# A change to a kernel

A Trainium2 kernel in Tile. Each change is traced through the code before it is run; then its result is given, and at the end why.

## The inputs

From the reference program:

~~~python
D_MODEL = 1024
BATCH = 1
SEQ = 256
DEPTH = 1
HEAD_DIM = 64
N_Q_HEADS = 8
N_KV_HEADS = 2
Q_REP = N_Q_HEADS // N_KV_HEADS
ATTN_WIDTH = N_Q_HEADS * HEAD_DIM
KV_WIDTH = N_KV_HEADS * HEAD_DIM
WINDOW = 128
ATTN_BLOCK = 128
N_GMLP_GROUPS = 8
GMLP_WIDTH = D_MODEL - ATTN_WIDTH
GMLP_GROUP_DIM = GMLP_WIDTH // N_GMLP_GROUPS
CHUNK = 128
MIX_WIDTH = ATTN_WIDTH + GMLP_WIDTH
IN_WIDTH = ATTN_WIDTH + 2 * KV_WIDTH + 2 * GMLP_WIDTH
N_EXPERTS = 32
TOP_K = 4
D_FF = D_MODEL
SWIGLU_LIMIT = 7.0
SWIGLU_ALPHA = 1.702
MOE_BLOCK = 128
LN_EPS = 1e-5
DEEPNORM_ALPHA = (2.0 * DEPTH) ** 0.25
DEEPNORM_BETA = (8.0 * DEPTH) ** -0.25
NEG_INF = -1e30
RWKV_HEADS = 8
RWKV_WIDTH = RWKV_HEADS * HEAD_DIM
MOBA_HEADS = 8
MOBA_WIDTH = MOBA_HEADS * HEAD_DIM
DECAY_LORA = 64
AAA_LORA = 64
GATE_LORA = 160
MOBA_BLOCK = 256
MOBA_TOPK = 3
Q_CHUNK = 64
ROT_DIM = HEAD_DIM // 4
ROPE_THETA = 500000.0
D_FF_2 = 2816
CONV_WIDTH = 3
NORM_EPS = 1e-6
GN_EPS = 64e-5
N_BRANCH = 2
def setup_inputs(seed=0):
    out = dict(first_inputs(seed))
    for name, value in second_inputs(seed + 1).items():
        if name != "x":
            out[name + "_2"] = value
    return out
def setup_inputs(seed=0):
    import zlib
    import numpy as np
    out = dict(_drawn_inputs(seed))
    spreads = {}
    factors = {'b_in': 3.254,
     'sinks': 8.0,
     'ln_v_g': 5.522,
     'ln_v_b': 8.0,
     'b_spatial': 3.985,
     'b_router': 3.525,
     'b_gate': 8.0,
     'b_up': 8.0,
     'b_down': 4.965,
     'norm1_g_2': 4.241,
     'w_decay_up_2': 8.0,
     'aaa_bias_2': 4.257,
     'rwkv_k_k_2': 35.88,
     'rwkv_k_a_2': 3.127,
     'rwkv_ln_g_2': 64.0,
     'rwkv_ln_b_2': 63.68,
     'q_norm_g_2': 22.34,
     'k_norm_g_2': 79.735,
     'norm2_g_2': 14.282,
     'ffn_conv_b_2': 22.184}
    for name, (base, spread) in spreads.items():
        noise = np.random.default_rng([zlib.crc32(name.encode()), seed]).standard_normal(out[name].shape)
        drawn = base * np.exp(spread * noise) if base else spread * noise
        out[name] = jnp.asarray(drawn.astype(out[name].dtype))
    for name, factor in factors.items():
        out[name] = (out[name] * factor).astype(out[name].dtype)
    return out
~~~

## The kernel

This version passes the check below. Parts that the changes do not touch are left out, as marked.

~~~python
import math
from contextlib import ExitStack
import numpy as np
import concourse.bacc as bacc
import concourse.bass as bass
import concourse.tile as tile
from concourse import bass_utils, mybir
from concourse._compat import with_exitstack
from concourse.masks import make_identity
F32 = mybir.dt.float32
F32R = mybir.dt.float32r
BF = mybir.dt.bfloat16
# ... lines 13 to 52 left out
class Net:
# ... lines 54 to 58 left out
        self.after = {}
# ... lines 60 to 166 left out
    def front(self, fctx):
# ... lines 168 to 249 left out
        self.after = {0: after_kv, 2: after_q, 4: after_g, 7: after_wo}
# ... lines 251 to 350 left out
            S.activation(st[:, 2], st[:, 2], AF.Exp)
        def normalise(i):
            t, cs = groups[i]
            n, nk = len(cs), 128 * (t + 1)
            sb, st = P[i], ST[i]
            V.tensor_tensor(st[:, 3], st[:, 3], st[:, 2], op=OP.add)
            V.reciprocal(st[:, 3], st[:, 3])
            for s in range(2):
                (G if s else V).tensor_tensor(sb[:, s], sb[:, s], st[:, 3, s, :, None].to_broadcast([128, n, nk]),
                                              op=OP.mult)
        def trp(i):
            t, cs = groups[i]
            n = len(cs)
            for s in range(2):
                pt = bank("s", [128, n, t + 1, 128])
                for j in range(n):
                    for b in range(t + 1):
                        self.tr(pt[:, j, b, :], P[i][:, s, j, b * 128:(b + 1) * 128])
                (S.copy if s else V.tensor_copy)(P[i][:, s], pt.rearrange("p j b q -> p j (b q)"))
        def pv(i, dst):
            t, cs = groups[i]
            n = len(cs)
            po = bank("mm", [128, n, 128])
            for j, c in enumerate(cs):
                for b in range(t + 1):
                    for s in range(2):
                        self.mm(po[64 * s:64 * s + 64, j, :], v[:, b, 64 * (c // 2):64 * (c // 2) + 64],
                                P[i][:, s, j, b * 128:(b + 1) * 128], start=b == 0, stop=b == t)
            evict_parts([x[:, cs[0]:cs[-1] + 1, t * 128:(t + 1) * 128] for x in dst], po)
        gx = carve(2, 1024, (NT, 512))
        uT = carve(3, 1024, (4, T))
        def gate_half(pg, i):
            w = self.parts("g")
            for kk in range(2):
                k = 2 * i + kk
                for t in range(NT):
                    self.product(pg[t], [x[:, k, t * 128:(t + 1) * 128] for x in xp], [x[:, kk, :] for x in w],
                                 k == 0, k == KC - 1)
            freed()
        def u_chunk(c):
            S.activation(uT[:, c, :], channels("u"), AF.Gelu_apprx_tanh, bias=bqs[:, 6 + c:7 + c])
        for i in range(3):
            scores(i)
        r = self.h
        for t in range(NT):
            for n in range(2):
                ns = slice(n * 512, (n + 1) * 512)
                V.scalar_tensor_tensor(r[:, t, ns], self.x[:, t, ns], ALPHA, L["bout"][:, ns], op0=OP.mult, op1=OP.add)
        p = bank("s", [128, 4, 128])
        for gg in range(8):
            self.mm(p[64 * (gg % 2):64 * (gg % 2) + 64, gg // 2, :], self.ones[:, 0:64], wT[:, gg, :])
        for c in range(4):
            V.scalar_tensor_tensor(L["bsb"][:, c], p[:, c], bqs[:, 30 + c:31 + c], L["bsb"][:, c], op0=OP.mult, op1=OP.add)
        pg = [bank("mm", [128, 512]) for _ in range(NT)]
        gate_half(pg, 0)
        normalise(0)
        gate_half(pg, 1)
        normalise(1)
        normalise(2)
        gate_half(pg, 2)
        gate_half(pg, 3)
        trp(0)
        for t in range(NT):
            V.tensor_tensor(gx[:, t], pg[t], L["bg"], op=OP.add)
            S.activation(gx[:, t], gx[:, t], AF.Gelu_apprx_tanh)
        g = gx.rearrange("p t (g d) -> p (t g) d", g=8)
        st = fp.tile([128, 16, 6], F32, name="gst")
        mv = fp.tile([128, 16, 2], F32, name="gmv")
        for j in range(16):
            V.bn_stats(st[:, j, :], g[:, j, :])
        for j in range(16):
            V.bn_aggr(mv[:, j, :], st[:, j, :])
        u_chunk(0)
        trp(1)
        trp(2)
        rs = self.rsqrt(fp, mv[:, :, 1], 16, add=1e-5)
        nb = fp.tile([128, 8], F32, name="gnb")
        V.scalar_tensor_tensor(nb, mv[:, 8:16, 0], -1.0, rs[:, 8:16], op0=OP.mult, op1=OP.mult)
        gt = g[:, 0:8]
        V.tensor_tensor(gt, gt, mv[:, 0:8, 0:1].to_broadcast([128, 8, 64]), op=OP.subtract)
# ... lines 431 to 439 stand in the diff
        through("c1")
        for c0 in (0, 2):
            p = bank("s", [128, 2, NT, 128])
            for c in range(2):
                for t in range(NT):
                    for s in range(2):
                        gg = 2 * (c0 + c) + s
                        self.mm(p[64 * s:64 * s + 64, c, t, :], gx[:, t, 64 * gg:64 * gg + 64], wT[:, gg, :])
            d = carve(0, 256 * c0, (2, NT, 128))
            uv = uT[:, c0:c0 + 2, :]
            for c in range(2):
                V.scalar_tensor_tensor(d[:, c], p[:, c], bqs[:, 26 + c0 + c:27 + c0 + c],
                                       L["bsb"][:, c0 + c, None, :].to_broadcast([128, NT, 128]), op0=OP.mult, op1=OP.add)
            V.tensor_tensor(uv, uv, d.rearrange("p c t s -> p c (t s)"), op=OP.mult)
            evict_parts([x[:, 4 + c0:6 + c0, :] for x in xp], uv)
        through("c0", "c2", "c3", "c4")
        wr = L["wr"]
        wrg = fp.tile([128, KC, NE], F32, name="wrg")
        V.tensor_tensor(wrg, wr, bqs[:, 18:26, None].to_broadcast([128, KC, NE]), op=OP.mult)
        lst = [f2.tile([128, 4, 6], F32, tag="lst", name=self.nm("lst")) for _ in range(NT)]
        pe, le, pl = {}, {}, {}
        def by_experts(key, w, rhs, n, ks=range(KC)):
            if key not in pe:
                pe[key] = bank("s", [128, n])
            for k in ks:
                j = k % 4
                self.mm(pe[key][32 * j:32 * j + 32, :], w[:, k, :], rhs(k), start=k < 4, stop=k >= 4)
            return pe[key]
        cb = fp.tile([128, 2, NE], F32, name="cb")
        hT = fp.tile([128, KC, T], F32, name="hT")
        def evict(t, n, p, q=0, w=512):
            rr = r[:, t, n * 512 + q:n * 512 + q + w]
            V.tensor_tensor(rr, rr, p, op=OP.add)
            for x in range(0, w, 256):
                V.bn_stats(lst[t][:, 2 * n + (q + x) // 256, :], rr[:, x:x + 256])
        def turned(t, c0, n):
            p = bank("s", [128, n, 128])
            for c in range(n):
                self.tr(p[:, c, :], r[:, t, (c0 + c) * 128:(c0 + c + 1) * 128])
            S.copy(hT[:, c0:c0 + n, t * 128:(t + 1) * 128], p)
        def routed(t, c0, n):
            by_experts(t, wrg, lambda k: hT[:, k, t * 128:(t + 1) * 128], 128, range(c0, c0 + n))
            if c0 + n == KC:
                le[t] = f2.tile([128, 128], F32, tag="le", name=self.nm("le"))
                S.copy(le[t], pe[t])
        def logits(t):
            pl[t] = bank("s", [128, NE])
            self.mm(pl[t], le[t], ist)
        def norm(t):
            mv = f2.tile([128, 2], F32, tag="lmv", name=self.nm("lmv"))
            nm = f2.tile([128, 2], F32, tag="lnm", name=self.nm("lnm"))
            V.bn_aggr(mv, lst[t])
            V.tensor_scalar(nm[:, 0:1], mv[:, 0:1], -1.0, None, op0=OP.mult)
            return self.rsqrt(f2, mv[:, 1:2], 1, add=1e-5), nm
        def router(t):
            p, (rs, nm) = pl[t], fac[t]
            q = f2.tile([128, NE], F32, tag="lq", name=self.nm("lq"))
            V.scalar_tensor_tensor(q, cb[:, 1], nm[:, 0:1], p, op0=OP.mult, op1=OP.add)
            V.scalar_tensor_tensor(self.lg[:, t, :], q, rs, cb[:, 0], op0=OP.mult, op1=OP.add)
            V.max(self.top[:, t, :], self.lg[:, t, :])
            V.tensor_tensor(nm[:, 1:2], nm[:, 0:1], rs, op=OP.mult)
        def spread(t):
            rs, nm = fac[t]
            S.activation(self.by_chunks(self.x[:, t, :]), self.by_rows(r[:, t, :]), AF.Identity, scale=rs, bias=nm[:, 1:2])
        def out_half(p, ts, i, w, cs=slice(0, 512)):
            for kk in range(2):
                k = 2 * i + kk
                for t in ts:
                    self.product(p[t], [x[:, k, t * 128:(t + 1) * 128] for x in xp],
                                 [x[:, kk, cs] for x in w], k == 0, k == KC - 1)
        bf, bp = L["bf"], fp.tile([128, 3, 512], BF, name="bp")
        po = [bank("mm", [128, 512]) for _ in range(NT)]
        for i in range(4):
            out_half(po, range(NT), i, self.parts("wo0"))
            freed()
            if i < 3:
                S.copy(bp[:, i], bf)
                if i < 2:
                    V.tensor_tensor(bf, bf, bp[:, i], op=OP.subtract)
            if i == 1:
# ... lines 520 to 1117 left out
    def stream(self):
# ... lines 1119 to 1128 left out
        for key, c0, n in (("lora", 1536, 288), ("k", 512, 512), ("r", 0, 512), ("v", 1024, 512),
                           ("mq", 1824, 512), ("mk", 2336, 512), ("mv", 2848, 512),
# ... lines 1131 to 1211 left out
    def mixer2(self, tctx):
# ... lines 1213 to 1220 left out
            return ps.tile(shape, F32, tag=tag, bufs=BUFS[tag], name=self.nm(tag))
        def pjb(shape):
            return bank("pj", shape)
        omu = mp.tile([128, 15], F32, name="omu")
        mu = self.vcol("rwkv_mu_2", 0, 15)
        G.tensor_scalar(omu, mu, -1.0, 1.0, op0=OP.mult, op1=OP.add)
        oka = mp.tile([128, 4], F32, name="oka")
        G.tensor_scalar(oka, self.vcol("rwkv_k_a_2", 0, 4), -1.0, 1.0, op0=OP.mult, op1=OP.add)
        brk = mp.tile([128, 4, 2], F32, name="brk")
        for p in range(4):
            G.tensor_scalar(brk[:, p, :], self.bones, self.vcol("rwkv_r_k_2", p), None, op0=OP.mult)
        selp = mp.tile([8, 8, 64], F32, tag="X", name="selp")
        G.tensor_copy(selp, self.ident[0:8, 0:8, None].to_broadcast([8, 8, 64]))
        def big(tag, shape=(4, T)):
            return mp.tile([128, *shape], F32, tag=tag, name=self.nm(tag))
        self.warm(bank("s", [128, 128]), self.acc[:, 0, 0:128], WARM[0])
        hpt = [mp.tile([128, KC, T], F32R, tag=f"hT{i}", name=f"h2p{i}") for i in range(2)]
        self.transposed_parts(self.h, hpt, lambda i: bank("pj" if i < 2 else "y", [128, 4, 128]),
                              ((0, 0), (1, 0), (0, 4), (1, 4)))
        z, zl = big("z", (12, T)), big("zl")
        def rproj(nme, j0, chunks, tags, mid={}):
            pb = [bank(tag, [128, T]) for tag in tags]
            for hf in range(4):
                w = self.parts(nme)
                for i, (c0, m) in enumerate(chunks):
                    for kk_ in range(2):
                        k = 2 * hf + kk_
                        self.product(pb[i][:m], [x[:, kk_, c0:c0 + m] for x in w], [x[:, k, :] for x in hpt],
                                     k == 0, k == KC - 1)
                self.freed()
                if hf in mid:
                    mid[hf]()
            for i, (_, m) in enumerate(chunks):
                j = j0 + i
                d = z[:, j] if j < 12 else zl[:, j - 12]
                src = pb[i]
                S.activation(d[:m], src[:m], AF.Copy, scale=omu[:m, j:j + 1])
                V.scalar_tensor_tensor(d[:m, 1:], src[:m, 0:T - 1], mu[:m, j:j + 1], d[:m, 1:],
                                       op0=OP.mult, op1=OP.add)
        four = [(128 * i, 128) for i in range(4)]
        rproj("lora", 12, [(0, 128), (128, 128), (256, 32)], ("s",) * 3)
        S.activation(zl[0:64, 0, :], zl[0:64, 0, :], AF.Tanh)
        sx = mp.tile([128, 2, T], F32, name="sx")
        e1, cs, inc, av, tmp = (big(n) for n in ("e1", "cs", "inc", "av", "tmp"))
        kk, rt = big("kk"), big("rt")
        r, k, v = z[:, 0:4, :], z[:, 4:8, :], z[:, 8:12, :]
        def lora_up(p0):
            pd, pa = bank("s", [128, 2, T]), bank("s", [128, 2, T])
            for i in range(2):
                c = slice((p0 + i) * 128, (p0 + i + 1) * 128)
                self.mm(pd[:, i, :], self.wda[0:64, c], zl[0:64, 0, :])
                self.mm(pa[:, i, :], self.wda[64:128, c], zl[64:128, 0, :])
            for i in range(2):
                S.activation(e1[:, p0 + i, :], pd[:, i, :], AF.Sigmoid, bias=self.vcol("decay_bias_2", p0 + i))
            for i in range(2):
                S.activation(av[:, p0 + i, :], pa[:, i, :], AF.Sigmoid, bias=self.vcol("aaa_bias_2", p0 + i))
            for i in range(2):
                p = p0 + i
                V.tensor_tensor_scan(cs[:, p, :], self.resets, e1[:, p, :], 0.0, op0=OP.mult, op1=OP.add)
        pjy = ("pj", "pj", "y", "y")
        rproj("k", 4, four, pjy, {1: lambda: lora_up(0), 2: lambda: lora_up(2)})
        for p in range(4):
            V.tensor_scalar(kk[:, p, :], k[:, p, :], self.vcol("rwkv_k_k_2", p), None, op0=OP.mult)
        S.activation(tmp, kk, AF.Square)
        S.activation(sx[:, 0, :], zl[:, 1, :], AF.Sigmoid)
        S.activation(sx[0:32, 1, :], zl[0:32, 2, :], AF.Sigmoid)
        V.tensor_tensor(e1, cs, e1, op=OP.subtract)
        rproj("r", 0, four, ("s",) * 4)
        rn, nrm = [], mp.tile([128, 16], F32, name="nrm")
        nT = mp.tile([8, T], F32, name="nT")
        def norms():
            pn = bank("s", [128, NT, 8])
            for t in range(NT):
                for p in range(4):
                    self.mm(pn[:, t, 2 * p:2 * p + 2], tmp[:, p, t * 128:(t + 1) * 128], self.bones)
            V.tensor_copy(nrm, pn.rearrange("p t h -> p (t h)"))
            rn.append(self.rsqrt(mp, nrm, 16, floor=1e-24))
            S.activation(e1, e1, AF.Exp, scale=-KAPPA)
        def norms_turned():
            pn = bank("s", [8, NT, 128])
            for t in range(NT):
                self.tr(pn[:, t, :], rn[0][:, 8 * t:8 * t + 8])
            V.tensor_copy(nT, pn)
            S.activation(inc, cs, AF.Exp, scale=-KAPPA)
            S.activation(cs, cs, AF.Exp, scale=KAPPA)
        def factors():
            for p in range(4):
# ... lines 1308 to 1314 stand in the diff
                self.mm(p[:, i, :], selp[:, 2 * (p0 + i):2 * (p0 + i) + 2, :], nT)
            V.tensor_tensor(kk[:, p0:p0 + 2, :], kk[:, p0:p0 + 2, :], p, op=OP.mult)
        V.scalar_tensor_tensor(av, kk, -1.0, av, op0=OP.mult, op1=OP.mult)
        V.tensor_tensor(k, k, tmp, op=OP.mult)
        V.tensor_tensor(kk, kk, e1, op=OP.mult)
        V.tensor_tensor(av, av, cs, op=OP.mult)
        kt = big("zl")
        V.tensor_tensor(kt, k, cs, op=OP.mult)
        G.tensor_tensor(tmp, r, k, op=OP.mult)
        dend = mp.tile([128, 4, 4], F32, name="dend")
        V.tensor_copy(dend, inc.rearrange("p c (n s) -> p c n s", s=64)[:, :, :, 63])
        dv = dend.rearrange("p c n -> p (c n)")[:, :, None].to_broadcast([128, 16, 64])
        bh, kh = cs, e1
        def ends(E, dst, src):
            E.tensor_tensor(dst.rearrange("p c (n s) -> p (c n) s", s=64), src.rearrange("p c (n s) -> p (c n) s", s=64),
                            dv, op=OP.mult)
        ends(G, kh, kt)
        QK = self.h.rearrange("p t (q h d) -> p t q h d", q=2, d=64)
        MV = mp.tile([128, NT, 512], F32, name="MV")
        qkT = mp.tile([128, 2, 4, T], F32, tag="qkT", name="qkT")
        attT = self.h[:, 0, :].rearrange("p (c t) -> p c t", c=4)
        msq = mp.tile([128, 2, NT * 8], F32, name="msq")
        def tproj(nme, evict, lhs=hpt, nh=4, tag="pj"):
            pb = []
            def step(hf):
                if hf == 0:
                    pb.extend(bank(tag, [128, 512]) for _ in range(NT))
                w = self.parts(nme)
                for t in range(NT):
                    for kk_ in range(2):
                        k = 2 * hf + kk_
                        self.product(pb[t], [x[:, k, t * 128:(t + 1) * 128] for x in lhs], [x[:, kk_, :] for x in w],
                                     k == 0, k == 2 * nh - 1)
                if hf == nh - 1:
                    for t in range(NT):
                        evict(t, pb[t])
                self.freed()
            return [lambda hf=hf: step(hf) for hf in range(nh)]
        def qk_evict(q):
            def f(t, p):
                S.copy(QK[:, t, q], p.rearrange("p (h d) -> p h d", h=8))
                sq = m2.tile([128, 512], F32, tag="PT", name=self.nm("sq"))
                S.activation(sq, p, AF.Square)
                V.tensor_reduce(msq[:, q, 8 * t:8 * t + 8], sq.rearrange("p (h d) -> p h d", h=8), op=OP.add, axis=AX.X)
            return f
        for f in tproj("mq", qk_evict(0)):
            f()
        Mab = big("Mab", (16, 128))
        for t in range(NT):
            ts = slice(t * 128, (t + 1) * 128)
            bb = [bank("s", [128, 4, 128]) for _ in range(2)]
            for p in range(4):
                for s in range(2):
                    rr = slice(64 * s, 64 * s + 64)
                    self.mm(bb[s][:, p, :], av[rr, p, ts], kk[rr, p, ts])
            for s in range(2):
                V.tensor_tensor(Mab[:, 8 * t + s:8 * t + 8:2, :], bb[s],
                                self.mask3[:, 0:1, :].to_broadcast([128, 4, 128]), op=OP.mult)
        sc0 = dr.tile([128, 16, 16], F32, name="sc0")
        sc1 = dr.tile([128, 2, 16, 16], F32, name="sc1")
        sub = big("TA", (1024,))
        LB = sub[:, 0:256].rearrange("p (a b) -> p a b", a=16)
        XB = sub[:, 256:768].rearrange("p (q a b) -> p q a b", q=2, a=16)
        lt = sub[:, 768:768 + 225]
        G.memset(XB[:, 0], 0.0)
        G.memset(XB[:, 0].rearrange("p i c -> p (i c)")[:, 0:256:17], 1.0)
        for j in range(8):
            b = slice(16 * j, 16 * j + 16)
            nc.sync.dma_start(sc0.rearrange("(u b) j t -> b j u t", b=8)[j], Mab[b, :, b])
        nc.sync.dma_start(LB, sc0)
        AW = mp.tile([128, NT, 8, 2, 64], F32, tag="AW", name="AW")
        BK = mp.tile([128, NT, 2, 512], F32, name="BK")
        VT = mp.tile([128, NT, 512], F32, name="VT")
        def tokens(t, q, src):
            p = bank("s", [128, 4, 128])
            for c in range(4):
                self.tr(p[:, c, :], src[:, c, t * 128:(t + 1) * 128])
            if q == 0:
                S.copy(VT[:, t, :], p.rearrange("p c s -> p (c s)"))
            elif q == 1:
# ... lines 1395 to 1400 stand in the diff
        def gram(t):
            ts = slice(t * 128, (t + 1) * 128)
            for p in range(4):
                bb = [bank("s", [128, 3, 128]) for _ in range(2)]
                for q, (l, m) in enumerate(((kt, kk), (av, rt), (kt, rt))):
                    for s in range(2):
                        rr = slice(64 * s, 64 * s + 64)
                        self.mm(bb[s][:, q], l[rr, p, ts], m[rr, p, ts])
                for s in range(2):
                    V.tensor_tensor(M3[t][:, 2 * p + s], bb[s], self.mask3, op=OP.mult)
        ends(V, bh, av)
        gram(0)
        def substitution():
            for i in range(1, 16):
                w = lt[:, :i * i].rearrange("p (c j) -> p c j", j=i)
                V.tensor_tensor(w, XB[:, 0, 0:i, 0:i].rearrange("p j c -> p c j"),
                                LB[:, 0:i, i].rearrange("p (o j) -> p o j", o=1).to_broadcast([128, i, i]), op=OP.mult)
                yield
                V.tensor_reduce(XB[:, 0, i, 0:i], w, op=OP.add, axis=AX.X)
                yield
            V.tensor_copy(XB[:, 1].rearrange("p c i -> p i c"), XB[:, 0])
            nc.sync.dma_start(sc1, XB)
        def qk_norm(q):
            rs = []
            yield from self.rsqrt_steps(mp, msq[:, q], 16, mul=1.0 / 64, add=1e-6, out=rs)
            rs = rs[0].rearrange("p (t h) -> p t h", t=NT)
            for t in (1, 0):
                E = G if q < t else V
                E.tensor_tensor(QK[:, t, q], QK[:, t, q], rs[:, t, :, None].to_broadcast([128, 8, 64]), op=OP.mult)
                E.tensor_tensor(QK[:, t, q], QK[:, t, q], self.qkg[:, q:q + 1, :].to_broadcast([128, 8, 64]),
                                op=OP.mult)
                yield
            cos = self.cos[:, :, None, :].to_broadcast([128, NT, 8, 8])
            sin = self.sin[:, :, None, :].to_broadcast([128, NT, 8, 8])
            x1, x2 = QK[:, :, q, :, 0:8], QK[:, :, q, :, 8:16]
            rr = [m2.tile([128, NT, 8, 8], F32, tag="rr", bufs=4, name=self.nm("rr")) for _ in range(4)]
            for o, xx, cc in zip(rr, (x1, x2, x2, x1), (cos, sin, cos, sin)):
                V.tensor_tensor(o, xx, cc, op=OP.mult)
# ... lines 1439 to 1446 stand in the diff
        for t in range(NT):
            for q, src in enumerate((kk, bh, kh)):
                tokens(t, q + 1, src)
        pb = bank("s", [128, NT, 8])
        for t in range(NT):
            for p in range(4):
                self.mm(pb[:, t, 2 * p:2 * p + 2], tmp[:, p, t * 128:(t + 1) * 128], brk[:, p, :])
        bonus = mp.tile([128, NT, 8], F32, name="bonus")
        S.copy(bonus, pb)
        def load_x(t):
            X, XT = big("X", (8, 128)), big("XT", (8, 128))
            G.memset(X, 0.0)
            G.memset(XT, 0.0)
            for j in range(8):
                b = slice(16 * j, 16 * j + 16)
                v1 = sc1.rearrange("(t u b) q i c -> t b q i u c", t=NT, b=8)[t, j]
                nc.sync.dma_start(X[b, :, b], v1[0])
                nc.sync.dma_start(XT[b, :, b], v1[1])
            return X, XT
        def qk_tr(q):
            for t in range(NT):
                p = bank("s", [128, 4, 128])
                src = QK[:, t, q].rearrange("p h d -> p (h d)")
                for c in range(4):
                    self.tr(p[:, c, :], src[:, c * 128:(c + 1) * 128])
                S.copy(qkT[:, q, :, t * 128:(t + 1) * 128], p)
        groups = [(0, (0, 1, 2, 3)), (1, (0, 1)), (1, (2, 3))]
        PP = {}
        def scores(i):
            t, cs_ = groups[i]
            n, nk = len(cs_), 128 * (t + 1)
            pp = [bank("s", [128, n, nk]) for s in range(2)]
            sb2 = big(("e1", "cs")[i % 2], (2, n, nk))
            for j, c in enumerate(cs_):
                for s in range(2):
                    rr = slice(64 * s, 64 * s + 64)
                    self.mm(pp[s][:, j, :], qkT[rr, 0, c, t * 128:(t + 1) * 128], qkT[rr, 1, c, 0:nk])
            for s in range(2):
                sb = sb2[:, s]
                msk = (self.m1 if t else self.m0)
                V.scalar_tensor_tensor(sb, pp[s], 0.125, msk[:, None, :].to_broadcast([128, n, nk]),
                                       op0=OP.mult, op1=OP.add)
                st = m2.tile([128, 2, 4], F32, tag="ast", bufs=3, name=self.nm("ast"))
                mx, sm = (st[:, q, :n] for q in range(2))
                V.tensor_reduce(mx, sb, op=OP.max, axis=AX.X, negate=True)
                for j in range(n):
                    S.activation(sb[:, j, :], sb[:, j, :], AF.Exp, bias=mx[:, j:j + 1], accum_out=sm[:, j:j + 1])
                V.reciprocal(sm, sm)
                G.tensor_tensor(sb, sb, sm[:, :, None].to_broadcast([128, n, nk]), op=OP.mult)
                PP[i, s] = sb
        def pv(i):
            t, cs_ = groups[i]
            n = len(cs_)
            PT = []
            for s in range(2):
                pt = bank("s", [128, n, t + 1, 128])
                for j in range(n):
                    for b in range(t + 1):
                        self.tr(pt[:, j, b, :], PP[i, s][:, j, b * 128:(b + 1) * 128])
                PT.append(m2.tile([128, n, t + 1, 128], F32, tag="PT", name=self.nm("PT")))
                if s:
                    S.copy(PT[s], pt)
                else:
                    V.tensor_copy(PT[s], pt)
            po = bank("s", [128, n, 128])
            for j, c in enumerate(cs_):
                for b in range(t + 1):
                    for s in range(2):
                        self.mm(po[64 * s:64 * s + 64, j, :], MV[:, b, 128 * c + 64 * s:128 * c + 64 * s + 64],
                                PT[s][:, j, b, :], start=b == 0, stop=b == t)
            V.tensor_copy(attT[:, cs_[0]:cs_[-1] + 1, t * 128:(t + 1) * 128], po)
        gates = {}
        def gate(n):
            def f(t, p):
                if n not in gates:
                    gates[n] = big(("av", "kk", "zl", "tmp")[n], (NT, 512))
                S.activation(gates[n][:, t], p, AF.Sigmoid)
            return tproj(f"g{n}", f)
        tail = {}
        def tail_weights():
            tail["wgu"] = wgu = big("e1", (2, 512))
            nc.sync.dma_start(wgu[:, 0, :], a["w_gate_up_2"][0, 0:128, :])
            nc.sync.dma_start(wgu[0:32, 1, :], a["w_gate_up_2"][0, 128:160, :])
            tail["lngb"] = lngb = big("cs", (2, 512))
            nc.sync.dma_start(lngb[:, 0, :], bcast_rows(a["rwkv_ln_g_2"], 512))
            nc.sync.dma_start(lngb[:, 1, :], bcast_rows(a["rwkv_ln_b_2"], 512))
        def heads(ap):
            return ap.rearrange("p (h d) -> p h d", h=8)
        def normalised(t):
            y = yo[:, t]
            st = m2.tile([128, 8, 6], F32, tag="yst", name=self.nm("yst"))
            mv = m2.tile([128, 8, 2], F32, tag="ymv", name=self.nm("ymv"))
            for j in range(8):
                V.bn_stats(st[:, j, :], y[:, j, :])
            for j in range(8):
                V.bn_aggr(mv[:, j, :], st[:, j, :])
            V.tensor_tensor(y, y, mv[:, :, 0:1].to_broadcast([128, 8, 64]), op=OP.subtract)
            rs = self.rsqrt(m2, mv[:, :, 1], 8, add=64e-5)
            V.tensor_tensor(y, y, rs[:, :, None].to_broadcast([128, 8, 64]), op=OP.mult)
        def group_norm(t):
            wgu, lngb = tail["wgu"], tail["lngb"]
            y = yo[:, t]
            vb = m2.tile([128, 512], F32, tag="PT", name=self.nm("vb"))
            G.tensor_tensor(heads(vb), heads(VT[:, t, :]), bonus[:, t, :, None].to_broadcast([128, 8, 64]), op=OP.mult)
            G.tensor_tensor(vb, vb, lngb[:, 1, :], op=OP.add)
            p = bank("s", [128, 512])
            ts = slice(t * 128, (t + 1) * 128)
            self.mm(p, sx[:, 0, ts], wgu[:, 0, :], stop=False)
            self.mm(p, sx[0:32, 1, ts], wgu[0:32, 1, :], start=False)
            V.tensor_tensor(y, y, heads(lngb[:, 0, :]), op=OP.mult)
            V.tensor_tensor(y, y, heads(vb), op=OP.add)
            V.tensor_tensor(heads(VT[:, t, :]), y, heads(p), op=OP.mult)
        attp = []
        def att_parts():
            p = mp.tile([128, 2, 4, T], F32R, tag="qkT", name="attp")
            S.copy(p[:, 0], attT)
            V.tensor_tensor(p[:, 1], attT, p[:, 0].bitcast(F32), op=OP.subtract)
            attp.extend(p[:, i] for i in range(2))
        def branch_b(n):
            def f(t, p):
                gb = gates[2 + n][:, t]
                V.tensor_tensor(gb, gb, p, op=OP.mult)
            return tproj(f"bb{n}", f, attp, 2, ("y", "pj")[n])
        mvs = tproj("mv", lambda t, p: S.copy(MV[:, t, :], p))
        g3 = gate(3)
        fill = [lambda: scores(0), g3[0], lambda: scores(1), g3[1], lambda: pv(0), lambda: pv(1), lambda: scores(2), g3[2], lambda: pv(2), g3[3], att_parts, tail_weights]
        for n in (2, 0, 1):
            fill += gate(n)
        def filler(n=1):
            for _ in range(n):
                if fill:
                    fill.pop(0)()
        ST = {}
        yo = AW[:, :, :, 0, :]
        for t in range(NT):
            ts = slice(t * 128, (t + 1) * 128)
            M = M3[t]
            X, XT = load_x(t)
            if t == 0:
# ... lines 1586 to 1593 stand in the diff
            p = bank("y", [128, 8, 64])
            for h in range(8):
                self.mm(p[:, h, :], M[:, h, 0, :], VT[:, t, 64 * h:64 * h + 64])
            S.copy(AW[:, t, :, 1, :], p)
            Z = big("inc", (8, 128))
            for lvl, msk in enumerate((self.off16, self.off32)):
                for h0 in (0, 4):
                    p = bank("s", [128, 4, 128])
                    for h in range(4):
                        self.mm(p[:, h, :], Mab[:, 8 * t + h0 + h, :], X[:, h0 + h, :])
                    V.tensor_tensor(Z[:, h0:h0 + 4, :], p, msk[:, None, :].to_broadcast([128, 4, 128]), op=OP.mult)
                filler()
                for h0 in (0, 4):
                    hs = slice(h0, h0 + 4)
                    if lvl == 0:
                        p = bank("s", [128, 4, 128])
                        for h in range(h0, h0 + 4):
                            self.mm(p[:, h - h0, :], XT[:, h, :], Z[:, h, :])
                    p2 = bank("s", [128, 4, 128])
                    for h in range(h0, h0 + 4):
                        self.mm(p2[:, h - h0, :], Z[:, h, :], XT[:, h, :])
                    if lvl == 0:
                        V.tensor_tensor(X[:, hs, :], X[:, hs, :], p, op=OP.add)
                    V.tensor_tensor(XT[:, hs, :], XT[:, hs, :], p2, op=OP.add)
                filler()
            self.dump(f"XT{t}", XT)
            TA = big("TA", (8, 2, 64))
            for h0 in (0, 4):
                p = bank("s", [128, 4, 128])
                for h in range(4):
                    self.mm(p[:, h, :], XT[:, h0 + h, :], AW[:, t, h0 + h].rearrange("p a d -> p (a d)"))
                S.copy(TA[:, h0:h0 + 4].rearrange("p h a d -> p h (a d)"), p)
            filler()
            QT = mp.tile([128, 4, 128], F32, tag="QT", name=self.nm("QT"))
            p = bank("s", [128, 4, 128])
            for h in range(8):
                s = h % 2
                self.mm(p[64 * s:64 * s + 64, h // 2, :], TA[:, h, 0, :], M[:, h, 1, :])
            V.tensor_tensor(QT, p, rt[:, :, ts], op=OP.add)
            NM = {}
            for c in range(2):
                ch = 2 * t + c
                if ch == 3:
                    continue
                rr = slice(64 * c, 64 * c + 64)
                p = bank("s", [128, 2, 4, 64])
                for h in range(8):
                    s, hp = h % 2, h // 2
                    hc = slice(64 * h, 64 * h + 64)
                    self.mm(p[64 * s:64 * s + 64, 0, hp, :], BK[rr, t, 0, hc], TA[rr, h, 1, :], stop=False)
                    self.mm(p[64 * s:64 * s + 64, 0, hp, :], BK[rr, t, 1, hc], VT[rr, t, hc], start=False)
                    if ch:
                        self.mm(p[64 * s:64 * s + 64, 1, hp, :], TA[rr, h, 0, :], BK[rr, t, 0, hc])
                nm = mp.tile([128, 2, 4, 64], F32, tag=f"NM{c}", name=self.nm("NM"))
                S.copy(nm[:, 0], p[:, 0])
                if ch:
                    G.tensor_tensor(nm[:, 1], self.id64[:, None, :].to_broadcast([128, 4, 64]),
                                    dend[:, :, ch:ch + 1].to_broadcast([128, 4, 64]), op=OP.mult)
                    V.tensor_tensor(nm[:, 1], nm[:, 1], p[:, 1], op=OP.add)
                NM[c] = nm
            yb = [bank("y", [128, 4, 64]) for _ in range(2)]
            for h in range(8):
                s, hp = h % 2, h // 2
                self.mm(yb[s][:, hp, :], M[:, h, 1, :], TA[:, h, 1, :], stop=False)
                self.mm(yb[s][:, hp, :], M[:, h, 2, :], VT[:, t, 64 * h:64 * h + 64], start=False, stop=True)
            yt = yo[:, t].rearrange("p (a s) d -> p a s d", s=2)
            S.copy(yt[:, :, 0, :], yb[0])
            S.copy(yt[:, :, 1, :], yb[1])
            for c in range(2):
                ch = 2 * t + c
                if ch < 3:
                    if ch == 0:
                        ST[1] = NM[0][:, 0]
                        continue
                    st = mp.tile([128, 4, 64], F32, tag="ST", bufs=2, name=self.nm("ST"))
                    p = bank("s", [128, 4, 64])
                    for h in range(8):
                        s, hp = h % 2, h // 2
                        hr = slice(64 * s, 64 * s + 64)
                        self.mm(p[hr, hp, :], NM[c][hr, 1, hp, :], ST[ch][hr, hp, :])
# ... lines 1674 to 1706 left out
        def branch_a(n):
# ... lines 1708 to 1711 left out
            return tproj(f"ba{n}", f, [yT[:, i] for i in range(2)], 2, ("y", "pj")[n])
# ... lines 1713 to 1720 left out
        ba, wo = [branch_a(n) for n in range(2)], tproj("wo0", out_evict(0), bT, tag="y")
# ... lines 1722 to 1822 left out
~~~

## The check

Each version is built for the chip and then run in the instruction-level simulator with its race detector on. The run must end, and the outputs must be finite and agree with the reference within bounds. A version can fail by a data race, a semaphore race, a deadlock, NaN or inf, wrong values, a read of memory that it has not written, or a refusal by the build. The simulator fills memory that was never written with NaN and refuses most reads of bytes that still belong to an earlier tile. Tile gives a tile its slot at its first write; tiles of one tag take their slots in the order in which the code first writes them, while other ready work may be reordered; a deadlock over slots is found when the kernel is built.

## Change 1, to the kernel above

~~~diff
--- before.py
+++ after.py
@@ -431,9 +431,9 @@
         V.tensor_tensor(gt, gt, rs[:, 0:8, None].to_broadcast([128, 8, 64]), op=OP.mult)
         u_chunk(1)
         u_chunk(2)
-        u_chunk(3)
         for j in range(8):
             S.activation(g[:, 8 + j, :], g[:, 8 + j, :], AF.Identity, scale=rs[:, 8 + j:9 + j], bias=nb[:, j:j + 1])
+        u_chunk(3)
         xp = part_tiles()
         for i in range(3):
             pv(i, xp)
@@ -1308,7 +1308,7 @@
                 S.activation(tmp[:, p, :], av[:, p, :], AF.Identity, scale=self.vcol("rwkv_k_a_2", p),
                              bias=oka[:, p:p + 1])
             G.tensor_tensor(rt, r, inc, op=OP.mult)
-        rproj("v", 8, four, pjy, {0: norms, 1: norms_turned, 2: factors})
+        rproj("v", 8, four, pjy, {0: norms, 1: factors, 2: norms_turned})
         for p0 in (0, 2):
             p = bank("s", [128, 2, T])
             for i in range(2):
@@ -1395,6 +1395,8 @@
                 S.copy(AW[:, t, :, 0, :], p.rearrange("p c (s d) -> p (c s) d", s=2))
             else:
                 S.copy(BK[:, t, q - 2, :], p.rearrange("p c s -> p (c s)"))
+        mks = tproj("mk", qk_evict(1))
+        mks[0]()
         for t in range(NT):
             tokens(t, 0, v)
         M3 = {0: big("z", (8, 3, 128))}
@@ -1439,8 +1441,6 @@
                 yield
             V.tensor_tensor(x1, rr[0], rr[1], op=OP.subtract)
             V.tensor_tensor(x2, rr[2], rr[3], op=OP.add)
-        mks = tproj("mk", qk_evict(1))
-        mks[0]()
         self.alternate(substitution(), qk_norm(0))
         for f in mks[1:]:
             f()
@@ -1586,8 +1586,8 @@
                 self.alternate(qk_norm(1))
                 for f in mvs[:4]:
                     f()
+                qk_tr(0)
                 qk_tr(1)
-                qk_tr(0)
             filler(2)
             if t == 1:
                 normalised(0)
~~~

### Trace

1. The diff, hunk by hunk:
   - Hunk 1 issues `u_chunk(3)` after the eight `AF.Identity` activations on `g[:, 8 + j, :]`. It touches `uT` (carve 3), `gx` (carve 2) and the stream key "u".
   - Hunk 2 swaps the callbacks of `rproj("v", ...)`: `factors` runs at hf 1 and `norms_turned` at hf 2. It touches `tmp`, `rt`, `inc`, `cs`, `nT` and one "s" bank.
   - Hunks 3 and 4 move `mks = tproj("mk", ...)` and `mks[0]()` from after `qk_norm` to before `tokens(t, 0, v)`. They touch two "pj" banks and the weight stream.
   - Hunk 5 puts `qk_tr(0)` before `qk_tr(1)`. It touches `QK`, `qkT` and "s" banks.

2. Hunk 1. Does an activation on `g` need `uT`, or the reverse? `g` is a view of `gx`, `carve(2, 1024, (NT, 512))`; `u_chunk(3)` writes `uT[:, 3, :]`, from `carve(3, 1024, (4, T))`. Each holds 1024 elements under its own first index. The activations read `rs[:, 8 + j:9 + j]` and `nb[:, j:j + 1]`, for j = 0, 4, 7 columns 8, 12, 15 of `rs`. Both are written before this point. `uT` is first read at `uv = uT[:, c0:c0 + 2, :]`, after both places. The four "u" chunks stay in the order 0, 1, 2, 3, and the printed activations take no weights. The body of `channels` is left out, but its calls keep their order. Nothing is lost here.

3. Hunk 2, the loop of `rproj`. Each trip takes weights, issues the products, calls `self.freed()`, then `if hf in mid: mid[hf]()`.
   - hf 0: `norms` reads `tmp` (the squares of `kk`) through matmuls into `pn`, fills `nrm`, appends `rn[0]`, and rewrites `e1` with exp.
   - hf 1: `factors` now runs. For p = 0, 1, 2, 3 it writes `tmp[:, p, :]` from `av[:, p, :]`. The matmuls of `norms` read the squares earlier in the program, so this overwrite is a tracked write after read. `av` was written by both `lora_up` calls, and `oka` at the start.
   - hf 2: `norms_turned` reads `rn[0]`, writes `nT`, then `inc`, then `cs`.
   - hf 3: no callback.

4. Who writes the operands of the last line in `factors`, `G.tensor_tensor(rt, r, inc, op=OP.mult)`? `r` is `z[:, 0:4, :]`, written by `rproj("r", 0, four, ...)`, which is complete. For `inc`, the tile comes from `e1, cs, inc, av, tmp = (big(n) for n in ...)`, and `big` only calls `mp.tile`; it puts no bytes there. Writers printed before hf 1: `lora_up` writes `e1`, `av` and `cs`; `S.activation(tmp, kk, AF.Square)` writes `tmp`; `V.tensor_tensor(e1, cs, e1, ...)` writes `e1`; `norms` writes `nrm`, `rn[0]` and `e1`. None names `inc`.

5. Is there a write of `inc` that the scheduler could place ahead of the read? The first is `S.activation(inc, cs, AF.Exp, scale=-KAPPA)` in `norms_turned`, now traced at hf 2. Dependencies follow traced order, so the read at hf 1 cannot depend on a later write; the later write instead has to respect the earlier read. Before the change the writer was at hf 1 and the reader at hf 2, a read after write. Now the multiply reads all 4 × 256 columns of `inc` before this tile holds any value. The later `Z = big("inc", (8, 128))` is another tile and comes much later. The read is unwritten on every schedule.

6. Is `rt` repaired later? It has no second printed writer before `gram(0)` reads `rt[rr, p, ts]`, and `QT` adds it too. The bad product would flow on, but the access itself fails first.

7. Hunks 3 and 4. Does the early `mks[0]()` take weights out of turn? The stream lists "mq" then "mk"; the "mq" steps have finished, and the lines it overtakes call no `self.parts`. Its lhs `hpt` remains live. Its two "pj" banks follow those of "mq", whose `qk_evict(0)` is already traced. `tokens` and `gram` use "s" banks, so no bank passes between them. `msq[:, 1]` is written only in the last step. The move closes.

8. Hunk 5. Both `QK[:, t, 0]` and `QK[:, t, 1]` are normalised by then: `qk_norm(0)` ran beside `substitution()` and `qk_norm(1)` just before. `qk_tr(0)` writes `qkT[:, 0]` and `qk_tr(1)` writes `qkT[:, 1]`, disjoint parts; `scores` comes later through `filler`. The order is free.

9. Weighing: hunks 1, 3, 4 and 5 only move independent work. Hunk 2 makes `factors` read `inc` ahead of its first write, with certainty. That is a read of a tile without bytes of its own, which either still belong to an earlier tile or were never written. NaN downstream would be the consequence rather than the first fault. The forecast is a failure by an unwritten read.

Verdict before the run: it reads memory that it has not written, or goes out of bounds (chance of passing: 2 in 100).

### Result

The version read memory that it had not written, or went out of bounds.

~~~text
RuntimeError: Attempt to read data for sbuf tensor inc_850_5370 (id: 561) accessed memory that's potentially conflicting with
  - w_797_4990 (line 163, id: 522)
~~~

## Trying a fix

Steps 4 and 5 found this: tile `inc_850_5370` (id 561) is read by `rt`'s multiply before any write, while its bytes still conflict with `w_797_4990` (line 163, id 522). The exp filling `inc` must precede that multiply; placing it in `factors` keeps the swap.

~~~diff
--- before.py
+++ after.py
@@ -1302,5 +1302,4 @@
                 self.tr(pn[:, t, :], rn[0][:, 8 * t:8 * t + 8])
             V.tensor_copy(nT, pn)
-            S.activation(inc, cs, AF.Exp, scale=-KAPPA)
             S.activation(cs, cs, AF.Exp, scale=KAPPA)
         def factors():
@@ -1308,4 +1307,5 @@
                 S.activation(tmp[:, p, :], av[:, p, :], AF.Identity, scale=self.vcol("rwkv_k_a_2", p),
                              bias=oka[:, p:p + 1])
+            S.activation(inc, cs, AF.Exp, scale=-KAPPA)
             G.tensor_tensor(rt, r, inc, op=OP.mult)
         rproj("v", 8, four, pjy, {0: norms, 1: factors, 2: norms_turned})
~~~

`inc` is now filled at hf 1, directly before `rt` reads it. At that point `cs` still holds the scan sums, since its in-place exp stays in `norms_turned` at hf 2. No tile or bank is added, and `factors` uses no PSUM bank. The remaining risk is a second fault from the early `mks[0]()`, through the left-out weight stream or the slots of "pj"; the printed order speaks against it. Chance of passing: 90 in 100.

The patched version passed the check.

The pass confirms that filling `inc` at hf 1, right before the multiply, closes the fault; the patched version was not run on a chip. The patch cures it and adds no more order than the data needs. The swap stays, but the exp of `inc` keeps its old place at hf 1 instead of moving to hf 2. Putting that exp at the end of `norms` would also supply the write. The other hunks passed only together with the patched hunk 2. The tile's full name and id and the conflict with `w_797_4990` come from the message, not from steps 4 and 5; the message names the tile, and the printed code names the multiply as its first reader.

## Why change 1 failed

The deciding rule, that a tile's bytes must be written before they are read, comes from the check and the message. Before the change, `norms_turned` at hf 1 filled `inc` and `factors` at hf 2 read it, so the order of the callbacks alone protected the multiply. By the code a chip would be harmed too: `rt` would be `r` times stale bytes. No chip was run.

The trace in hindsight. The forecast was right. Steps 4 and 5 decided it, and both hold. Step 9 left open whether the bytes "still belong to an earlier tile or were never written"; the message settles this for the earlier tile. Step 2 rested in part on the left-out body of `channels`, and step 7 on the left-out body of `parts` and the left-out number of "pj" banks. The patched version keeps the moves closed in steps 2, 7 and 8, and its pass fits those findings. No second fault showed, as the trace had expected.

To carry over. When callbacks that run between weight steps are swapped, list for each tile a callback reads what writes the bytes it reads, and check that such a write, with the value the reader needs, still comes before the read; allocating the tile supplies no bytes.
